# A change to a kernel

A Trainium2 kernel in Tile. Each change is traced through the code before it is run; then its result is given, and at the end why.

## The inputs

From the reference program:

~~~python
D_MODEL = 1024
BATCH = 1
SEQ = 512
DEPTH = 1
MIX_WIDTH = D_MODEL
CONV_WIDTH = MIX_WIDTH // 2
CONV_GROUPS = 8
CONV_K = 3
RET_WIDTH = MIX_WIDTH - CONV_WIDTH
RET_HEADS = 4
RET_HEAD_DIM = RET_WIDTH // RET_HEADS
RET_CHUNK = 128
ROPE_BASE = 10000.0
D_FF = 4 * D_MODEL
NORM_EPS = 1e-6
IN_COLS = 3 * CONV_WIDTH + 4 * RET_WIDTH
HEAD_DIM = 64
N_FOX_HEADS = 8
N_DSA_HEADS = 8
N_IDX_HEADS = 4
IDX_DIM = 64
TOPK_MAX = 256
Q_BLOCK = 128
N_BUCKETS = 32
MAX_DISTANCE = 128
D_FF_2 = 4 * D_MODEL
EPS = 1e-6
FOX_W = N_FOX_HEADS * HEAD_DIM
DSA_W = N_DSA_HEADS * HEAD_DIM
SPLIT_SIZES = [
    FOX_W, FOX_W, FOX_W,
    N_FOX_HEADS,
    DSA_W, DSA_W, DSA_W,
    N_IDX_HEADS * IDX_DIM,
    IDX_DIM,
    N_IDX_HEADS,
    D_MODEL, D_MODEL,
]
D_IN = int(sum(SPLIT_SIZES))
SPLIT_POINTS = [int(v) for v in np.cumsum(SPLIT_SIZES)[:-1]]
_drawn_inputs = setup_inputs
def setup_inputs(seed=0):
    out = dict(first_inputs(seed))
    for name, value in second_inputs(seed + 1).items():
        if name != "x":
            out[name + "_2"] = value
    return out
def setup_inputs(seed=0):
    import zlib
    import numpy as np
    out = dict(_drawn_inputs(seed))
    spreads = {}
    factors = {'ret_norm_g': 2.887,
     'g_norm1_2': 5.156,
     'b_forget_2': 7.234,
     'g_norm2_2': 3.928,
     'g_final_2': 2.906}
    for name, (base, spread) in spreads.items():
        noise = np.random.default_rng([zlib.crc32(name.encode()), seed]).standard_normal(out[name].shape)
        drawn = base * np.exp(spread * noise) if base else spread * noise
        out[name] = __import__('jax').numpy.asarray(drawn.astype(out[name].dtype))
    for name, factor in factors.items():
        out[name] = (out[name] * factor).astype(out[name].dtype)
    return out
~~~

## The kernel

This version passes the check below. Parts that the changes do not touch are left out, as marked.

~~~python
import numpy as np
import concourse.bass as bass
from concourse import mybir
F32 = mybir.dt.float32
F32R = mybir.dt.float32r
AF = mybir.ActivationFunctionType
OP = mybir.AluOpType
AX = mybir.AxisListType
S = 512
D = 1024
NT = S // 128
KT = D // 128
EPS = 1e-6
NEG = -1.0e30
LOWEST = -3.0e38
# ... lines 16 to 21 stand in the diff
for _n, _c in VECS:
    VOFF[_n] = _o
    _o += _c
NV = _o
def weight_groups():
    g = []
    def full(key, w, c0, n, r0=0):
        for j in range(n):
            g.append(((key, j), w, r0, 8, c0 + 256 * j, 256))
    full("rq", "w_in", 1536, 2)
    full("rk", "w_in", 2048, 2)
    full("rv", "w_in", 2560, 2)
    full("rg", "w_in", 3072, 2)
    for half in range(2):
        for key, c0 in (("cc", 512), ("ch", 1024), ("cb", 0)):
            g.append(((key, half), "w_in", 0, 8, c0 + 256 * half, 256))
    full("wo", "w_out", 0, 4)
    for up, down in (((0, 1), 0), ((2,), 1), ((3,), 2), ((), 3)):
        for c in up:
            full("up%d" % c, "w_up", 1024 * c, 4)
        full("dn%d" % down, "w_down", 0, 4, 1024 * down)
    full("qi", "w_in_2", 3080, 1)
    for j in range(2):
        g.append((("qf", j), "w_in_2", 0, 8, 256 * j, 256))
        g.append((("kf", j), "w_in_2", 0, 8, 512 + 256 * j, 256))
        g.append((("vf", j), "w_in_2", 0, 8, 1024 + 256 * j, 256))
    full("qd", "w_in_2", 1544, 2)
    full("kd", "w_in_2", 2056, 2)
    full("vd", "w_in_2", 2568, 2)
    full("gf", "w_in_2", 3404, 4)
    for j in range(2):
        g.append((("bf", j), "w_branch_fox_2", 0, 4, 512 * j, 512))
    full("gd", "w_in_2", 4428, 4)
    for j in range(2):
        g.append((("bd", j), "w_branch_dsa_2", 0, 4, 512 * j, 512))
    full("wo2", "w_out_2", 0, 4)
    for up, down in (((0, 1), 0), ((2,), 1), ((3,), 2), ((), 3)):
        for c in up:
            full("m%d" % c, "w_mlp1_2", 1024 * c, 4)
        for hf in range(2):
            for kk in range(2):
                g.append((("o%d" % down, 2 * hf + kk), "w_mlp2_2", 1024 * down + 512 * kk, 4, 512 * hf, 512))
# ... lines 64 to 66 left out
def laid_out(inp):
    f = {k: np.asarray(v) for k, v in inp.items()}
    out = {}
    x = f["x"].reshape(S, D)
    out["x_t"] = x.T.reshape(KT, 128, S).transpose(1, 0, 2)
    k = shape_constants()
    vecs = np.concatenate([f[n].reshape(-1, 128) for n, _ in VECS], 0).T
    out["consts"] = np.concatenate([vecs] + [k.pop(n) for n in ("k_ident", "k_mask", "k_ind")], 1)
    out.update(k)
    w = np.empty((len(GROUPS), 128, 2048), np.float32)
    for j, (_, name, r0, nk, c0, nc_) in enumerate(GROUPS):
        w[j] = f[name][r0:r0 + 128 * nk, c0:c0 + nc_].reshape(nk, 128, nc_).transpose(1, 0, 2).reshape(128, 2048)
    out["wts"] = w
    sm = np.zeros((8, 128, 128), np.float32)
    wi2 = f["w_in_2"].reshape(8, 128, -1)
    sm[:, :, 0:68] = wi2[:, :, 3336:3404]
    sm[:, :, 96:104] = wi2[:, :, 1536:1544]
    out["wsmall"] = sm.transpose(1, 0, 2)
# ... lines 85 to 88 left out
def shape_constants():
    half = 64
    inv = (1.0 / (10000.0 ** (np.arange(half) / half)).astype(np.float32)).astype(np.float32)
    ang = (np.arange(S, dtype=np.float32)[:, None] * inv[None, :]).astype(np.float32)
# ... lines 93 to 95 left out
    x = np.arange(S)[None, :] - np.arange(128)[:, None]
    dec = []
    for h in range(4):
        g = np.log(1.0 - 2.0 ** (-5.0 - h))
        dec.append(np.where(x >= 0, np.exp(g * np.maximum(x, 0)), 0.0) * 128 ** -0.5)
# ... lines 101 to 113 left out
def dap(ap, off, dims):
    return bass.AP(tensor=ap.tensor, offset=ap.offset + off, ap=dims)
class Kern:
# ... lines 117 to 122 left out
    def S8(self, shape, dt=F32, name="s8t"):
        return self.s8.tile(shape, dt, tag="s8", name=name)
    def act(self, nk, dt, name):
        aps = []
        for t0 in range(0, nk, 4):
            t = self.S8([128, min(4, nk - t0), S], dt, name)
            aps += [t[:, j, :] for j in range(min(4, nk - t0))]
        return aps
    def W5(self, name, dt=F32, n=S):
        return self.wk.tile([128, n], dt, tag="w5", name=name)
    def X4(self, name, n=D):
        return self.wk.tile([128, n], F32, tag="x4", bufs=3, name=name)
    def P(self, tag, name):
        return self.ps.tile([128, S], F32, tag=tag, bufs={"M": 3, "A": 2, "B": 2, "C": 1}[tag], name=name)
    def small(self, n, name):
        return self.sm.tile([128, n], F32, tag="sm", name=name)
# ... lines 139 to 146 left out
    def wdma(self, j):
# ... lines 148 to 150 left out
        if GROUPS[j][0] == ("qi", 0):
            raw = self.S8([128, nk, ncol], F32, "raw")
        else:
            raw = self.wp.tile([128, nk, ncol], F32, tag="raw", bufs=2, name="raw")
        self.nc.sync.dma_start(raw, self.I["wts"][j].rearrange("p (k c) -> p k c", k=nk))
        self.gdma[j] = raw
    def wsplit(self, j, part, parts=2, by_k=False):
# ... lines 158 to 163 left out
        if j not in self.gsplit:
            if GROUPS[j][0] in (("rq", 0), ("qi", 0), ("m0", 0), ("m0", 1)):
                hi, lo = (self.S8([128, nk, ncol], F32R, "wqi") for _ in range(2))
            else:
                hi = self.wp.tile([128, nk, ncol], F32R, tag="whi", bufs=2, name="whi")
                lo = self.wp.tile([128, nk, ncol], F32R, tag="wlo", bufs=2, name="wlo")
            self.gsplit[j] = (hi, lo, set())
        hi, lo, done = self.gsplit[j]
        if (part, parts) in done:
            return
        done.add((part, parts))
        if by_k:
            ks = slice(part * nk // parts, (part + 1) * nk // parts)
            a, b, c = raw[:, ks, :], hi[:, ks, :], lo[:, ks, :]
        else:
            cs = slice(part * ncol // parts, (part + 1) * ncol // parts)
# ... lines 180 to 191 left out
        mm(ps, lh, rh, start=start, stop=False)
        mm(ps, lh, rl, start=False, stop=False)
        mm(ps, ll, rh, start=False, stop=stop)
    def tiles_T(self, cols, xh, xl, ts=slice(0, S), ks=None, part=(True, True), pss=None):
# ... lines 196 to 198 left out
        if pss is None:
            pss = [self.P(self.banks.pop(0) if self.banks else "M" if j < 3 else "C", "mmps")[:, :n]
                   for j in range(len(cols))]
        for k in ks:
            for ps, (hi, lo, m) in zip(pss, cols):
                cs = slice(m * 128, (m + 1) * 128)
# ... lines 205 to 207 left out
    def tile_N(self, ps, hi, lo, i, xh, xl, k0=0, nk=8, start=True, stop=True):
        mm = self.nc.tensor.matmul
        ts = slice(i * 128, (i + 1) * 128)
# ... lines 211 to 260 left out
    def rstd(self, dst, ss, n, width, bias=EPS):
        ms = self.small(width, "ms")
        if isinstance(bias, float):
            self.nc.vector.tensor_scalar(ms, ss, 1.0 / n, bias, op0=OP.mult, op1=OP.add)
        else:
            self.nc.vector.scalar_tensor_tensor(ms, ss, 1.0 / n, bias, op0=OP.mult, op1=OP.add)
        self.nc.gpsimd.tensor_tensor(dst, ms, self.mhalf[:, :width], op=OP.pow)
    def colsum(self, ps1, sq, i):
        self.nc.tensor.matmul(ps1, sq[:, i * 128:(i + 1) * 128], self.ones[:, 0:1], start=True, stop=True)
    def hilo(self, hi, lo, src, scale=None):
        nc = self.nc
        if scale is None:
            nc.scalar.activation(hi, src, AF.Copy)
            nc.vector.tensor_tensor(lo, src, hi.bitcast(F32), op=OP.subtract)
        else:
            nc.scalar.mul(hi, src, scale)
            nc.vector.scalar_tensor_tensor(lo, src, scale, hi.bitcast(F32), op0=OP.mult, op1=OP.subtract)
    def bcast_cols(self, cols, tag, name):
        ps = self.P(tag, name)
        for i in range(cols.shape[1]):
            self.nc.tensor.transpose(ps[:, i * 128:(i + 1) * 128], cols[:, i:i + 1].to_broadcast([128, 128]),
                                     self.ident)
        return ps[:, :128 * cols.shape[1]]
    def norm_apply(self, items):
        nc = self.nc
        last = None
        for hi, lo, src, g, rB, shift in items:
            t = self.W5("na")[:, :src.shape[1]]
            nc.vector.scalar_tensor_tensor(t, src, g, rB, op0=OP.mult, op1=OP.mult)
            nc.scalar.activation(hi, t, AF.Identity, bias=shift)
# ... lines 291 to 295 left out
    def start(self):
# ... lines 297 to 303 left out
        if WARM:
            ps = self.P("A", "wu")
            for _ in range(WARM):
                nc.tensor.matmul(ps[:, :128], self.ones, self.ones, start=True, stop=True)
        C = cp.tile([128, NV + 258], F32, name="C")
        nc.gpsimd.dma_start(C, I["consts"])
        self.V, self.ident = C[:, :NV], C[:, NV:NV + 128]
        self.mask, self.ind = C[:, NV + 128:NV + 256], C[:, NV + 256:NV + 258]
        self.ht = [self.S8([128, 4, S], F32, "hT") for _ in range(2)]
        self.h = [self.ht[k // 4][:, k % 4, :] for k in range(KT)]
        raw, parts = [], []
        for g in range(2):
            raw.append(self.wp.tile([128, 8, 256], F32, tag="raw", bufs=2, name="raw"))
            parts.append(I["wts"][g].rearrange("p (k c) -> p k c", k=8))
            self.gdma[g] = raw[g]
        chunks = ((0, 1), (1, 2), (2, 4), (4, 6), (6, 8))
        for a, b in chunks:
            nc.sync.dma_start(raw[0][:, a:b, :], parts[0][:, a:b, :])
            nc.sync.dma_start(self.ht[a // 4][:, a % 4:a % 4 + b - a, :], I["x_t"][:, a:b, :])
            nc.sync.dma_start(raw[1][:, a:b, :], parts[1][:, a:b, :])
        self.rope = self.S8([128, 2, S], F32, "rope")
        nc.sync.dma_start(self.rope, I["k_rope"].rearrange("p (a s) -> p a s", a=2))
        ssq = self.W5("ssq1")
# ... lines 327 to 329 left out
        def square(k):
            if k == 0:
                nc.scalar.activation(ssq, self.h[k], AF.Square)
            else:
                sq = self.W5("sq1")
                nc.scalar.activation(sq, self.h[k], AF.Square)
                self.later(lambda: nc.vector.tensor_tensor(ssq, sq, ssq, op=OP.add))
        for a, b in chunks:
            for k in range(a, b):
                self.hilo(uh[k], ul[k], self.h[k], self.col("norm1_g", k))
# ... lines 340 to 356 left out
    def stats1(self, ssq):
        nc, cp = self.nc, self.cp
        self.rs, self.rsh = cp.tile([128, 4], F32, name="rs1"), cp.tile([128, 4], F32, name="rsh1")
        ps = self.P("A", "st1")
        for i in range(NT):
# ... lines 362 to 364 left out
    def spread_rstd1(self):
        nc = self.nc
        pb = self.bcast_cols(self.rs, "A", "rB")
        self.rB, self.rBB = self.W5("rB"), self.W5("rBB")
        for a in range(2):
            nc.vector.tensor_tensor(self.rope[:, a, :], pb, self.rope[:, a, :], op=OP.mult)
        nc.scalar.copy(self.rB, pb)
        nc.vector.tensor_tensor(self.rBB, self.rB, self.rB, op=OP.mult)
    def l1_inproj(self, pss0):
# ... lines 374 to 376 left out
        self.rv = self.S8([128, NT, S], F32, "rv")
        self.G = self.S8([128, NT, S], F32, "G")
        self.yh, self.yl = self.act(8, F32R, "yh"), self.act(8, F32R, "yl")
        self.dec = self.S8([128, 4, S], F32, "dec")
        prod, cv = {}, {}
        rg = {}
        def late_loads():
            nc.gpsimd.dma_start(self.dec, self.I["k_dec"].rearrange("p (h s) -> p h s", h=4))
            rg["b"] = self.W5("rgb")
            nc.gpsimd.dma_start(rg["b"], dap(self.I["ret_norm_g"], 0, [[0, 128], [1, S]]))
        def ev_rope(dst):
            def ev(m, ps):
                t1, t2 = self.W5("rp1"), self.W5("rp2")
                nc.scalar.copy(t2[0:64], ps[64:128])
                nc.scalar.copy(t2[64:128], ps[0:64])
                nc.vector.tensor_tensor(t1, ps, cosT, op=OP.mult)
                nc.vector.tensor_tensor(t2, t2, sinT, op=OP.mult)
                nc.vector.tensor_tensor(dst[m], t1, t2, op=OP.add)
# ... lines 395 to 402 left out
        def ev_g(g):
            def ev(b, ps):
                cs = slice(g * 256, (g + 1) * 256)
                for t in range(2):
                    i = 2 * b + t
                    p = ps[:, 256 * t:256 * t + 256]
                    w = self.W5("th", n=256)
                    nc.scalar.activation(w, p, AF.Tanh, scale=self.rsh[:, i:i + 1])
# ... lines 411 to 414 left out
        def ev_cc(j, ps):
            t = self.W5("cp", n=S + 2)
# ... lines 417 to 419 left out
        def ev_ch(j, ps):
            t = prod.pop(j)
            nc.vector.tensor_tensor(t[:, 2:], ps, t[:, 2:], op=OP.mult)
            c = self.W5("cv")
            nc.vector.tensor_scalar(c, t[:, 0:S], self.col("conv_w", j), None, op0=OP.mult)
            nc.vector.scalar_tensor_tensor(c, t[:, 1:S + 1], self.col("conv_w", 4 + j), c, op0=OP.mult, op1=OP.add)
            nc.vector.scalar_tensor_tensor(c, t[:, 2:S + 2], self.col("conv_w", 8 + j), c, op0=OP.mult, op1=OP.add)
# ... lines 427 to 429 left out
        def ev_cb(j, ps):
            y = cv[j]
            nc.vector.tensor_tensor(y, ps, y, op=OP.mult)
            csq[j] = self.W5("csq")
            nc.scalar.activation(csq[j], y, AF.Square)
        def conv_norm(j):
            y = cv.pop(j)
            sq = csq.pop(j)
            pst = self.P("A", "cst")
            for i in range(NT):
# ... lines 440 to 443 left out
            rw = self.W5("crw")
            nc.vector.tensor_copy(rw.rearrange("p (a b) -> p a b", a=8), rs.unsqueeze(2).to_broadcast([128, 8, 64]))
            yield
            pb = self.P("A", "cb")
            for i in range(NT):
                nc.tensor.transpose(pb[:, i * 128:(i + 1) * 128], rw[:, i * 128:(i + 1) * 128], self.ident)
            nc.vector.scalar_tensor_tensor(y, pb, self.col("conv_norm_g", j), y, op0=OP.mult, op1=OP.mult)
            self.hilo(self.yh[j], self.yl[j], y)
            yield
        def ret(h):
            pts = self.S8([128, 1280], F32, "rpt")
            offs, pss, o = [], [], 0
            for j in range(NT):
                w = S - 128 * j
                if j < 3:
                    pf, c = self.P("A" if j < 2 else "B", "rs"), 0
                else:
                    c = 256
                pss.append(pf[:, c:c + w])
                nc.tensor.matmul(pss[j], self.rk[h][:, 128 * j:128 * j + 128], self.rq[h][:, 128 * j:],
                                 start=True, stop=True)
                offs.append(o)
                o += w
            for j in range(NT):
                w = S - 128 * j
                nc.vector.tensor_tensor(pts[:, offs[j]:offs[j] + w], pss[j], self.dec[:, h, :w], op=OP.mult)
            yield
            po = self.P("C", "ro")
            for i in range(NT):
                for j in range(i + 1):
                    c = offs[j] + (i - j) * 128
                    nc.tensor.matmul(po[:, i * 128:(i + 1) * 128], pts[:, c:c + 128],
                                     self.rv[:, j, h * 128:(h + 1) * 128], start=(j == 0), stop=(j == i))
            osb, y = self.W5("ro_sb"), self.W5("ry")
            ss, rs = self.small(4, "rss"), self.small(4, "rrs")
            nc.scalar.activation(osb, po, AF.Square)
            nc.vector.tensor_reduce(ss, osb.rearrange("p (i e) -> p i e", i=NT), axis=AX.X, op=OP.add)
            self.rstd(rs, ss, 128, 4)
            yield
            for i in range(NT):
                cs = slice(i * 128, (i + 1) * 128)
                nc.vector.scalar_tensor_tensor(y[:, cs], po[:, cs], rs[:, i:i + 1],
                                               self.G[:, i, h * 128:(h + 1) * 128], op0=OP.mult, op1=OP.mult)
            yield
            pt = self.P("B", "ryT")
            for i in range(NT):
                nc.tensor.transpose(pt[:, i * 128:(i + 1) * 128], y[:, i * 128:(i + 1) * 128], self.ident)
            self.hilo(self.yh[4 + h], self.yl[4 + h], pt)
# ... lines 492 to 502 left out
        def plan(g, *slots):
            for n in slots:
                side.setdefault(n, []).append(lambda: next(g))
# ... lines 506 to 509 left out
        side.setdefault(5, []).append(late_loads)
        hi, lo = self.group(("rk", 0))
        evq, evk = ev_rope(self.rq), ev_rope(self.rk)
        k0 = self.tiles_T([(hi, lo, 0)], self.uh, self.ul, ks=[0, 1, 2], part=(True, False), pss=[self.P("B", "mmps")])
# ... lines 514 to 517 left out
        k1 = self.tiles_T([(hi, lo, 1)], self.uh, self.ul, pss=[self.P("B", "mmps")])
# ... lines 519 to 528 left out
    def ada_start(self):
        self.cB = self.X4("cB")
        self.nc.gpsimd.dma_start(self.cB, dap(self.I["c_2"], 0, [[0, 128], [1, D]]))
# ... lines 532 to 534 left out
    def ada_load(self, j):
        if j < 48:
            self.adaw[j] = self.X4("adaw")
            self.nc.gpsimd.dma_start(self.adaw[j], self.I["w_ada_t"][j])
    def ada_step(self):
# ... lines 540 to 544 left out
        w = self.adaw.pop(j)
        self.nc.vector.scalar_tensor_tensor(w, w, 1.0, self.cB, op0=OP.mult, op1=OP.mult,
                                            accum_out=self.adac[:, j:j + 1])
# ... lines 548 to 565 left out
    def l1_outproj(self, tails):
        nc = self.nc
        self.u2h, self.u2l = self.act(KT, F32R, "u2h"), self.act(KT, F32R, "u2l")
        self.ssq = self.W5("ssq")
        def ev(m, ps):
            h = self.h[m]
            nc.vector.tensor_tensor(h, ps, h, op=OP.add)
            self.hilo(self.u2h[m], self.u2l[m], h, self.col("norm2_g", m))
            if m == 0:
                nc.scalar.activation(self.ssq, h, AF.Square)
            else:
                sq = self.W5("sq")
# ... lines 578 to 583 left out
        p0 = self.tiles_T(c0, self.yh, self.yl, ks=early[:3], part=(True, False))
# ... lines 585 to 588 left out
        self.tiles_T(c0, self.yh, self.yl, ks=early[3:], part=(False, False), pss=p0)
# ... lines 590 to 592 left out
        self.tiles_T(c1, self.yh, self.yl, ks=early[:2], part=(True, False), pss=p1)
        for g in tails:
            next(g)
        self.tiles_T(c1, self.yh, self.yl, ks=early[2:4], part=(False, False), pss=p1)
        self.tiles_T(c0, self.yh, self.yl, ks=[2, 3], part=(False, True), pss=p0)
# ... lines 598 to 601 left out
        self.tiles_T(c1, self.yh, self.yl, ks=early[4:] + [2, 3], part=(False, True), pss=p1)
        self.pend = lambda: [ev(2 + m, p1[m]) for m in range(2)]
        for g in (2, 3):
            for u in self.units_T(("wo", g), self.yh, self.yl, ev, 2 * g):
                self.unit(u)
        self.dump("yT", self.yh)
    def l1_rstd2(self):
        nc = self.nc
        self.r2B = self.W5("r2B")
        ps = self.P("A", "r2ps")
        nc.tensor.matmul(ps, self.ones, self.ssq, start=True, stop=True)
        t = self.W5("r2t")
        nc.vector.tensor_scalar(t, ps, 1.0 / D, EPS, op0=OP.mult, op1=OP.add)
        nc.vector.reciprocal(self.r2B, t)
    def up_evac(self, hh, hl, by=None):
        nc = self.nc
        def ev(m, ps, ts=slice(0, S)):
            r = self.W5("relu")[:, :ts.stop - ts.start]
# ... lines 620 to 633 left out
    def l1_down(self, c, store, acc):
        nc = self.nc
        hh, hl = store[c]
        def ev(m, ps, ts=slice(0, S)):
            h = self.h[m]
            if c == 0:
                nc.scalar.copy(acc[m], ps)
# ... lines 641 to 649 left out
        if c == 3:
            self.sqs = self.S8([128, 2, S], F32, "sqs")
        ng = 2 if c == 3 else 4
        return [u for g in range(ng) for u in self.units_T(("dn%d" % c, g), hh, hl, ev, 2 * g)]
    def squares(self, m, h):
        nc = self.nc
        t = self.X4("sqn").rearrange("p (w c) -> p w c", w=2) if m else None
        d = t if m else self.sqs
        nc.scalar.activation(d[:, 0], h, AF.Square)
        nc.scalar.activation(d[:, 1], h, AF.Square, scale=self.col("final_norm_g", m))
        if m:
            self.later(lambda: nc.vector.tensor_tensor(self.sqs, t, self.sqs, op=OP.add))
    def l1_mlp(self):
# ... lines 663 to 678 left out
        for n, f in enumerate((lambda: up(0, skip=1), lambda: up(1), lambda: dn(0), lambda: up(2), lambda: dn(1),
                               lambda: up(3, by=self.r2B), lambda: dn(2), lambda: dn(3))):
            for j, u in enumerate(f()):
# ... lines 682 to 688 left out
                if n == 6 and j == 1:
                    self.wdma(GIDX["qi", 0])
                if n == 6 and j in (5, 7):
                    self.wsplit(GIDX["qi", 0], (j - 5) // 2)
                self.unit(u, fill=self.ada_step)
        self.hd3 = store[3]
    def boundary(self):
# ... lines 696 to 699 left out
        TS = [slice(0, 256), slice(256, 512)]
# ... lines 701 to 707 left out
        def ev(m, th):
            ts = TS[th]
            sq = self.W5("sqh").rearrange("p (w c) -> p w c", w=2)
# ... lines 711 to 713 left out
            nc.scalar.activation(sq[:, 1], h, AF.Square, scale=fg[:, m:m + 1])
            self.later(lambda: nc.vector.tensor_tensor(self.sqs[:, :, ts], sq, self.sqs[:, :, ts], op=OP.add))
        def stats(th):
            ps = self.P("A", "bst")
# ... lines 718 to 723 left out
            nc.vector.tensor_scalar(em, ps[:, 0:2], EPS / D, EPS * EPS, op0=OP.mult, op1=OP.add)
            self.rstd(r1[th], ps[:, 2:4], D, 2, bias=em)
            self.rstd(rf[th], ps[:, 0:2], D, 2)
        def spread(th):
            pb[th] = self.bcast_cols(r1[th], "B", "r1B")
        def apply(th, ks):
            ts = TS[th]
            self.norm_apply([(uh[k][:, ts], ul[k][:, ts], self.h[k][:, ts], self.cg1[:, k:k + 1], pb[th],
                              self.ada[:, k:k + 1]) for k in ks])
        def split(key):
            for p in range(2):
                self.wsplit(GIDX[key], p)
        self.group(("dn3", 2))
        for m in (4, 5):
            mm(m, 0)
        self.flush()
        split(("dn3", 3))
        ev(4, 0)
        ev(5, 0)
        self.wdma(GIDX["qf", 0])
        for m in (6, 7):
            mm(m, 0)
            ev(m, 0)
        self.later()
        mm(4, 1)
        stats(0)
        ev(4, 1)
        mm(5, 1)
        spread(0)
        ev(5, 1)
        apply(0, range(0, 4))
        mm(6, 1)
        ev(6, 1)
        apply(0, range(4, 5))
        mm(7, 1)
        ev(7, 1)
        self.later()
# ... lines 761 to 768 stand in the diff
                nc.scalar.copy(self.qi[:, m, TS[th]], pss[1 + m])
        p0 = self.tiles_T(cols, uh, ul, TS[0], ks=[0, 1, 2, 3], part=(True, False))
        stats(1)
        apply(0, range(7, 8))
        self.tiles_T(cols, uh, ul, TS[0], ks=[4, 5, 6], part=(False, False), pss=p0)
        spread(1)
        self.tiles_T(cols, uh, ul, TS[0], ks=[7], part=(False, True), pss=p0)
        apply(1, range(KT))
        first_evac(0, p0)
        p1 = self.tiles_T(cols, uh, ul, TS[1], pss=[self.P(t, "mmps")[:, :256] for t in "CAB"])
        split(("qf", 0))
        def rest():
            first_evac(1, p1)
            nc.vector.tensor_copy(self.kk[0:64], self.sf[0:64])
            nc.vector.tensor_copy(self.kk[64:128], self.sf[0:64])
        self.pend = rest
        self.rfs = rf
        self.dump("h2", self.h)
    def final_norm1(self):
        nc = self.nc
        pf = self.P("B", "rfBp")
        for th in range(2):
            for i in range(2):
                nc.tensor.transpose(pf[:, (2 * th + i) * 128:(2 * th + i + 1) * 128],
                                    self.rfs[th][:, i:i + 1].to_broadcast([128, 128]), self.ident)
        for k in range(KT):
            nc.vector.scalar_tensor_tensor(self.h[k], self.h[k], self.col("final_norm_g", k), pf,
                                           op0=OP.mult, op1=OP.mult)
            nc.gpsimd.dma_start(self.x1d[k], self.h[k])
            if k % 2:
                yield
        self.dump("x1", self.h)
    def l2_small_load(self):
        nc = self.nc
        t = self.S8([128, 2, 8, 128], F32R, "shi")
        self.shi, self.slo = t[:, 0], t[:, 1]
        r = self.X4("sraw").rearrange("p (k c) -> p k c", k=8)
# ... lines 806 to 808 left out
    def l2_forget(self):
        nc, I = self.nc, self.I
        sf = self.sf
        bf = self.bf
        R = slice(96, 104)
        z, a, m = self.W5("fz"), self.W5("fa"), self.W5("fm")
        nc.vector.tensor_scalar(z[R], sf[R], bf[R], None, op0=OP.add)
        nc.vector.tensor_scalar(m[R], z[R], 0.0, None, op0=OP.min)
        nc.scalar.activation(a[R], z[R], AF.Abs)
        nc.scalar.activation(a[R], a[R], AF.Exp, scale=-1.0)
        nc.scalar.activation(a[R], a[R], AF.Ln, bias=1.0)
        nc.vector.tensor_tensor(m[R], m[R], a[R], op=OP.subtract)
        fF = self.W5("fF")
        nc.gpsimd.memset(fF, 0.0)
        nc.vector.memset(z[R], 1.0)
        nc.vector.tensor_tensor_scan(fF[R], z[R], m[R], 0.0, op0=OP.mult, op1=OP.add)
        nc.vector.tensor_scalar(a[R], fF[R], -1.0, None, op0=OP.mult)
        nc.gpsimd.dma_start(self.fd, a[R])
        yield
        pw = self.P("A", "wiT")
        for i in range(NT):
            nc.tensor.transpose(pw[:, i * 128:(i + 1) * 128], sf[:, i * 128:(i + 1) * 128], self.ident)
        self.wi = self.l2.tile([128, NT, 4], F32, tag="wi", name="wi")
        nc.vector.tensor_scalar(self.wi, pw.rearrange("p (i c) -> p i c", i=NT)[:, :, 64:68], 0.5, None, op0=OP.mult)
        yield
        pF = self.P("A", "FT")
        for i in range(NT):
            nc.tensor.transpose(pF[:, i * 128:(i + 1) * 128], fF[:, i * 128:(i + 1) * 128], self.ident)
        self.Ft = self.l2.tile([128, NT, 8], F32, tag="Ft", name="Ft")
        nc.vector.tensor_copy(self.Ft, pF.rearrange("p (i c) -> p i c", i=NT)[:, :, 96:104])
        yield
    def bias_load(self):
# ... lines 841 to 843 left out
        self.oh = self.X4("oh", n=640)
        nc.gpsimd.dma_start(self.oh[0:32], I["k_onehot"])
        self.bf = self.l2.tile([128, 1], F32, tag="bf", name="bf")
        nc.gpsimd.dma_start(self.bf[96:104], dap(I["b_forget_2"], 0, [[1, 8], [1, 1]]))
    def bias_table(self):
        nc = self.nc
        t = self.X4("rbt", n=640)
        for c0, n in ((0, 512), (512, 128)):
            p = self.P("A", "rbp")
            nc.tensor.matmul(p[0:8, :n], self.rb, self.oh[0:32, c0:c0 + n], start=True, stop=True)
            nc.vector.tensor_copy(t[0:8, c0:c0 + n], p[0:8, :n])
        nc.gpsimd.dma_start(self.bd, t[0:8])
    def l2_select(self):
        nc = self.nc
        self.sel = self.S8([128, 3, S], F32, "sel")
        for i in (3, 2, 1):
            W = 128 * (i + 1)
            isc = self.W5("isc")
            for hd in range(4):
                R = slice(64 * (hd % 2), 64 * (hd % 2) + 64)
                ps = self.P("A", "ips")
                nc.tensor.matmul(ps[:, :W], self.qi[R, hd // 2, i * 128:(i + 1) * 128], self.kk[R, :W],
                                 start=True, stop=True)
                r = self.W5("ir")
                nc.scalar.activation(r[:, :W], ps[:, :W], AF.Relu, scale=0.125)
                if hd == 0:
                    nc.vector.tensor_scalar(isc[:, :W], r[:, :W], self.wi[:, i, 0:1], None, op0=OP.mult)
                else:
                    nc.vector.scalar_tensor_tensor(isc[:, :W], r[:, :W], self.wi[:, i, hd:hd + 1], isc[:, :W],
                                                   op0=OP.mult, op1=OP.add)
                yield
            nc.vector.tensor_tensor(isc[:, W - 128:W], isc[:, W - 128:W], self.mask, op=OP.add)
            wkt = self.W5("topk")
            src = isc
            for r in range(16):
                m8 = self.sm.tile([128, 8], F32, tag="m8", bufs=2, name="m8")
                nc.vector.max(m8, src[:, :W])
                nc.vector.match_replace(wkt[:, :W], m8, src[:, :W], LOWEST)
                src = wkt
                yield
            s = self.sel[:, i - 1, :W]
            nc.vector.tensor_tensor(s, isc[:, :W], wkt[:, :W], op=OP.is_gt)
            nc.vector.tensor_scalar(s, s, -NEG, NEG, op0=OP.mult, op1=OP.add)
            yield
    def heads(self, kind, order):
        nc = self.nc
        units = []
        q, k = self.act(4, F32, "q" + kind), self.act(4, F32, "k" + kind)
        v = self.S8([128, NT, S], F32, "v" + kind)
        self.qkv[kind] = (q, k, v)
        def evq(m, ps):
            nc.scalar.mul(q[m], ps, 0.125)
        def evk(m, ps):
            nc.scalar.copy(k[m], ps)
        def evv(g):
            return lambda b, ps: nc.scalar.copy(v[:, 2 * b:2 * b + 2, g * 256:(g + 1) * 256],
                                                ps.rearrange("p (t c) -> p t c", t=2))
        for o in order:
            g = int(o[1])
            if o[0] == "v":
                units += self.units_N(("v" + kind, g), self.uh, self.ul, evv(g))
            else:
                units += self.units_T((o[0] + kind, g), self.uh, self.ul, evq if o[0] == "q" else evk, 2 * g)
        return units
    def gate_units(self, kind):
        g = self.gates[kind] = self.act(KT, F32, "g" + kind)
        ev = lambda m, ps: self.nc.scalar.activation(g[m], ps, AF.Tanh, scale=0.5)
        return [u for j in range(4) for u in self.units_T(("g" + kind, j), self.uh, self.ul, ev, 2 * j)]
    def yacts(self, kind):
        self.y[kind] = (self.act(4, F32R, "y%sh" % kind), self.act(4, F32R, "y%sl" % kind))
    def l2_mix(self):
        nc = self.nc
        units = self.heads("f", ["q0", "k0", "v0", "q1", "k1", "v1"])
        units += self.heads("d", ["q0", "q1", "k0", "k1", "v0", "v1"])
        units += self.gate_units("f")
        self.yacts("f")
        def ev_bf(m, ps):
            g = self.gates["f"][m]
            nc.vector.scalar_tensor_tensor(g, g, 1.0, ps, op0=OP.add, op1=OP.mult)
        for j in range(2):
            units += self.units_T(("bf", j), *self.y["f"], ev_bf, 4 * j)
        units += self.gate_units("d")
        self.yacts("d")
        at = Attention(self)
        fn, fg, sel = self.final_norm1(), self.l2_forget(), self.l2_select()
        step = lambda g, n: sum(1 for _ in zip(range(n), g))
        n0, credit, selecting = 6, 0.0, True
# ... lines 931 to 937 stand in the diff
            def front(n=n, tick=tick):
                if n in (1, 4):
                    step(fg, 1)
                if tick:
                    at.front()
            def fill(n=n, tick=tick):
                nonlocal selecting
                if n == 0:
                    step(fg, 1)
                if n == n0 - 3:
                    at.bias(0)
                if n < 4:
# ... lines 950 to 959 stand in the diff
            at.chain_a()
            at.chain_b()
    def l2_merge(self):
        nc = self.nc
        self.mh, self.ml = self.act(KT, F32R, "mh"), self.act(KT, F32R, "ml")
        self.x2 = self.act(KT, F32, "x2")
        def ev(m, ps):
            t = self.W5("br")
            nc.vector.scalar_tensor_tensor(t, self.gates["d"][m], 1.0, ps, op0=OP.add, op1=OP.mult)
            nc.vector.tensor_tensor(t, t, self.gates["f"][m], op=OP.add)
            self.hilo(self.mh[m], self.ml[m], t)
        k = 0
        self.banks = list("AABBMMMCAA")
        for j in range(2):
            for u in self.units_T(("bd", j), *self.y["d"], ev, 4 * j):
                self.unit(u)
                nc.gpsimd.dma_start(self.x2[k], self.x1d[k])
                k += 1
    def l2_wout(self):
        nc = self.nc
        self.sqc = self.W5("sqc")
        TS = [slice(0, 256), slice(256, 512)]
        pss, r, pb = {}, {}, {}
        def ev(m, ps):
            x = self.x2[m]
            nc.vector.scalar_tensor_tensor(x, ps, self.gh[:, m:m + 1], x, op0=OP.mult, op1=OP.add)
            if m == 0:
                nc.scalar.activation(self.sqc, x, AF.Square)
            else:
                s = self.W5("sq2")
                nc.scalar.activation(s, x, AF.Square)
                self.later(lambda: nc.vector.tensor_tensor(self.sqc, s, self.sqc, op=OP.add))
        def evh(m, th):
            ts = TS[th]
            x = self.x2[m][:, ts]
            q = self.W5("sqh")[:, :256]
            nc.vector.scalar_tensor_tensor(x, pss[m][:, ts], self.gh[:, m:m + 1], x, op0=OP.mult, op1=OP.add)
# ... lines 997 to 1003 left out
        def stats(th):
            ps = self.P("A", "nst")
# ... lines 1006 to 1009 left out
        def spread(th):
            pb[th] = self.bcast_cols(r[th], "B", "r2Bp")
# ... lines 1012 to 1084 left out
    def x2_natural(self):
        nc = self.nc
        self.x2n = [self.S8([128, 2, D], F32, "x2n") for _ in range(2)]
        for i in range(NT):
            for hf in range(2):
                ps = self.P("AB"[hf], "x2T")
                for j in range(4):
                    nc.tensor.transpose(ps[:, j * 128:(j + 1) * 128], self.x2[4 * hf + j][:, i * 128:(i + 1) * 128],
                                        self.ident)
                nc.scalar.copy(self.x2n[i // 2][:, i % 2, hf * 512:(hf + 1) * 512], ps)
            yield
        self.gB = self.S8([128, 2, D], F32, "gB")
        nc.gpsimd.dma_start(self.gB[:, 1, :], dap(self.I["g_final_2"], 0, [[0, 128], [1, D]]))
        for hf in range(2):
            nc.scalar.copy(self.gB[:, 0, hf * 512:(hf + 1) * 512],
                           self.bcast_cols(self.ada[:, 40 + 4 * hf:44 + 4 * hf], "AB"[hf], "g2p"))
        yield
    def l2_down(self, c, store):
# ... lines 1103 to 1108 left out
        for hf in range(2):
            cs = slice(hf * 512, (hf + 1) * 512)
            pss = {}
            def make(kk, i, hf=hf, cs=cs, pss=pss):
                key = ("o%d" % c, 2 * hf + kk)
                halves = last and hf == 1 and i == NT - 1
                def residual(ps, cs, acc):
                    n = cs.stop - cs.start
                    t = self.W5("dt")[:, :n]
# ... lines 1118 to 1120 left out
                    if last:
                        nc.scalar.activation(t, x, AF.Square, accum_out=self.ssf[:, acc:acc + 1])
                def ev():
                    if kk == 0 or halves:
# ... lines 1125 to 1130 left out
                def mm():
                    hi, lo = self.group(key)
                    if kk == 0:
                        pss[i] = [self.P(t, "dn")[:, :256] for t in "MC"] if halves else self.P("AB"[i // 2], "dn")
                    if not halves:
                        self.tile_N(pss[i], hi, lo, i, hh, hl, 4 * kk, 4, start=(kk == 0), stop=(kk == 1))
                        return ev
                    for b in range(2):
                        bs = slice(256 * b, 256 * b + 256)
                        self.tile_N(pss[i][b], hi[:, :, bs], lo[:, :, bs], i, hh, hl, 4 * kk, 4, start=(kk == 0),
                                    stop=(kk == 1))
                        if kk == 1:
# ... lines 1143 to 1146 left out
                            residual(pss[i][b], slice(cs.start + 256 * b, cs.start + 256 * b + 256), 3 * i + 1 + b)
# ... lines 1148 to 1150 left out
            units += [make(kk, i) for kk in range(2) for i in range(NT)]
        return units
    def scaled(self, i, part):
# ... lines 1154 to 1158 left out
        final = i == NT - 1
# ... lines 1160 to 1165 left out
            nc.vector.tensor_tensor(x[:, 512:768], x[:, 512:768], g[:, 512:768], op=OP.mult)
            return
        ms, r = self.small(1, "ms"), self.small(1, "fr")
        nc.vector.scalar_tensor_tensor(ms, ss[:, part:part + 1], 1.0 / D, base, op0=OP.mult, op1=OP.add)
        nc.gpsimd.tensor_tensor(r, ms, self.mhalf[:, 0:1], op=OP.pow)
        of = self.out.rearrange("b s d -> (b s) d")[i * 128:(i + 1) * 128, :]
        if final:
            nc.vector.tensor_tensor(x[:, 768:], x[:, 768:], g[:, 768:], op=OP.mult)
            nc.vector.tensor_scalar(x[:, 512:], x[:, 512:], r, None, op0=OP.mult)
            nc.sync.dma_start(of[:, 512:], x[:, 512:])
            nc.scalar.mul(x[:, :512], x[:, :512], r)
            nc.scalar.dma_start(of[:, :512], x[:, :512])
            return
        (nc.vector if i == NT - 2 else nc.gpsimd).tensor_tensor(x[:, 512:], x[:, 512:], g[:, 512:], op=OP.mult)
        def end():
            nc.vector.tensor_scalar(x[:, 512:], x[:, 512:], r, None, op0=OP.mult)
            nc.scalar.mul(x[:, :512], x[:, :512], r)
            nc.sync.dma_start(of, x)
        self.later(end)
    def l2_mlp(self, store):
        up = lambda c, **k: self.mlp_up("m%d", c, self.uh, self.ul, store, **k)
        dn = lambda c: self.l2_down(c, store)
        xn = self.x2_natural()
        for n, f in enumerate((lambda: up(0, skip=2), lambda: up(1), lambda: dn(0), lambda: up(2), lambda: dn(1),
                               lambda: up(3), lambda: dn(2), lambda: dn(3))):
            for j, u in enumerate(f()):
                if n == 0 and j < 4:
                    next(xn)
                if n == 1 and j == 0:
                    next(xn)
                self.unit(u)
        self.flush()
    def build(self, upto=99):
        tc = self.tc
        from contextlib import ExitStack
        with ExitStack() as st:
            P = lambda name, bufs, **kw: st.enter_context(tc.tile_pool(name=name, bufs=bufs, **kw))
# ... lines 1203 to 1209 stand in the diff
            self.x1d = [dr.tile([128, S], F32, name="x1d%d" % k) for k in range(KT)]
            self.fd = dr.tile([8, S], F32, name="fd")
            self.bd = dr.tile([8, 640], F32, name="bd")
            self.ps = P("ps", 1, space=bass.MemoryType.PSUM)
            st.enter_context(tc.manual_schedule())
            p0 = self.start()
            tails = self.l1_inproj(p0)
            if upto < 1:
                return
            self.l1_outproj(tails)
            self.l1_mlp()
            self.boundary()
            if upto < 3:
                return
            self.l2_mix()
            self.l2_merge()
            store = self.l2_wout()
            if upto < 4:
                return
            self.l2_mlp(store)
# ... lines 1230 to 1264 stand in the diff
            else:
                m = K.mask if i == 0 else K.sel[:, i - 1, :W]
                nc.vector.tensor_tensor(d, bh[:, W - 1::-1], m, op=OP.add)
    def front(self):
        nc, K, n = self.nc, self.K, self.n
# ... lines 1270 to 1285 stand in the diff
            po = K.P("C", "po")
            for j in range(NT):
                for par in range(2):
                    h = 2 * a + par
                    nc.tensor.matmul(po[64 * par:64 * par + 64, j * 128:], v[:, j, h * 64:(h + 1) * 64],
                                     self.PT[kind, h][:, j, j * 128:], start=(j == 0), stop=(j == NT - 1),
                                     skip_group_check=True)
            yh, yl = K.y[kind]
# ... lines 1294 to 1342 stand in the diff
        "final_norm_g", "c_2", "w_ada_2", "b_ada_2", "g_norm1_2", "w_in_2", "b_forget_2", "rel_bias_2",
        "w_branch_fox_2", "w_branch_dsa_2", "w_out_2", "g_norm2_2", "w_mlp1_2", "w_mlp2_2", "g_final_2"]
def kernel(**inputs):
    import concourse.bacc as bacc
    import concourse.tile as tile
    from concourse.bass_utils import run_bass_kernel_spmd
    nc = bacc.Bacc("TRN2", target_bir_lowering=False, num_devices=1)
    arrays = laid_out({n: inputs[n] for n in _INS})
    I = {n: nc.dram_tensor(n, a.shape, mybir.dt.from_np(a.dtype), kind="ExternalInput").ap()
         for n, a in arrays.items()}
    out = nc.dram_tensor("out_0", N_OUT, F32, kind="ExternalOutput").ap()
    with tile.TileContext(nc) as tc:
        Kern(nc, tc, I, out).build()
    r = run_bass_kernel_spmd(nc, [arrays], core_ids=[0])
    return r.results[0]["out_0"]
~~~

## The check

Each version is built for the chip and then run in the instruction-level simulator with its race detector on. The run must end, and the outputs must be finite and agree with the reference within bounds. A version can fail by a data race, a semaphore race, a deadlock, NaN or inf, wrong values, a read of memory that it has not written, or a refusal by the build. The simulator fills memory that was never written with NaN and refuses most reads of bytes that still belong to an earlier tile. Tile gives a tile its slot at its first write; tiles of one tag take their slots in the order in which the code first writes them, while other ready work may be reordered; a deadlock over slots is found when the kernel is built.

## Change 1, to the kernel above

~~~diff
--- before.py
+++ after.py
@@ -16,6 +16,7 @@
 N_OUT = (1, S, D)
 LAG = 3
 WARM = 10
+RATE = (0.52, 0.8)
 VECS = [("norm1_g", 8), ("conv_w", 12), ("conv_norm_g", 4), ("norm2_g", 8), ("final_norm_g", 8),
         ("g_norm1_2", 8), ("g_norm2_2", 8), ("b_ada_2", 48)]
 VOFF, _o = {}, 0
@@ -761,8 +762,9 @@
         apply(0, range(5, 7))
         qg = self.gsplit[GIDX["qi", 0]]
         cols = [(self.shi, self.slo, 0), (qg[0], qg[1], 0), (qg[0], qg[1], 1)]
-        self.qi = self.S8([128, 2, S], F32, "qi")
-        self.kk, self.sf = self.W5("kk"), self.W5("sf")
+        qi = self.S8([128, 3, S], F32, "qi")
+        self.qi, self.kk = qi[:, 0:2], qi[:, 2]
+        self.sf = self.W5("sf")
         def first_evac(th, pss):
             nc.scalar.copy(self.sf[:, TS[th]], pss[0])
             for m in range(2):
@@ -931,7 +933,7 @@
         for n, u in enumerate(units):
             tick = False
             if n >= n0:
-                credit += (0.5 if u[2] else 1.0) * (0.7 if selecting else 1.0)
+                credit += (0.5 if u[2] else 1.0) * (RATE[0] if selecting else RATE[1])
                 if credit >= 0.99:
                     credit -= 1.0
                     tick = True
@@ -950,10 +952,12 @@
                     step(fn, 1)
                 if n >= 1 and selecting:
                     selecting = step(sel, 2 if n < 4 or tick else 3) > 0
-                if selecting and at.n == 15:
+                    if not selecting: print('SELDONE',n,at.n)
+                if selecting and at.n == 11:
                     step(sel, 1000)
                     selecting = False
             self.unit(u, front, fill=fill, chain=at if tick else None)
+        print('END',at.n,len(at.ticks),selecting)
         self.flush()
         while not at.done():
             at.front()
@@ -1203,7 +1207,7 @@
             self.cp = P("const", 1)
             self.s8 = P("s8", 16)
             self.wp = P("wts", 1)
-            self.wk = P("work", 7)
+            self.wk = P("work", 8)
             self.sm = P("small", 8)
             self.l2 = P("l2", 1)
             dr = P("dram", 1, space=bass.MemoryType.DRAM)
@@ -1230,35 +1234,39 @@
 class Attention:
     def __init__(self, K):
         self.K, self.nc = K, K.nc
-        self.ticks = [(kind, h, ii) for kind in "fd" for h in range(8) for ii in ((3, 0), (2, 1))]
+        self.ticks = [(kind, a, ii) for kind in "fd" for a in range(4) for ii in ((3,), (2,), (1, 0))]
         self.n = 0
         self.lg, self.bh, self.PT, self.qk = {}, {}, {}, {}
         self.pv_at, self.yev = {}, None
     def done(self):
         return self.n > len(self.ticks) + 1
     def bias(self, t):
-        if t >= len(self.ticks) or t % 2:
+        if t >= len(self.ticks) or t % 3:
             return
-        kind, h, _ = self.ticks[t]
-        bh = self.K.W5("bh")
-        if kind == "f":
-            self.nc.sync.dma_start(bh, dap(self.K.fd, h * S, [[0, 128], [1, S]]))
-        else:
-            self.nc.sync.dma_start(bh, dap(self.K.bd, h * 640, [[1, 128], [1, S]]))
-        self.bh[t // 2] = bh
+        kind, a, _ = self.ticks[t]
+        for h in (2 * a, 2 * a + 1):
+            bh = self.bh[kind, h] = self.K.W5("bh")
+            if kind == "f":
+                self.nc.sync.dma_start(bh, dap(self.K.fd, h * S, [[0, 128], [1, S]]))
+            else:
+                self.nc.sync.dma_start(bh, dap(self.K.bd, h * 640, [[1, 128], [1, S]]))
+    def parts(self, t):
+        _, a, ii = self.ticks[t]
+        r = []
+        for par in range(2):
+            o = 0
+            for i in ii:
+                r.append((2 * a + par, i, S * par + o, o, 128 * (i + 1)))
+                o += 128 * (i + 1)
+        return r
     def prep(self, t):
         if t >= len(self.ticks):
             return
         nc, K = self.nc, self.K
-        kind, h, ii = self.ticks[t]
-        bh = self.bh[t // 2]
-        lg = K.X4("lg", n=640)
-        self.lg[t] = lg
-        o = 0
-        for i in ii:
-            W = 128 * (i + 1)
-            d = lg[:, o:o + W]
-            o += W
+        kind = self.ticks[t][0]
+        lg = self.lg[t] = K.X4("lg")
+        for h, i, o, _, W in self.parts(t):
+            d, bh = lg[:, o:o + W], self.bh[kind, h]
             if kind == "f":
                 nc.scalar.activation(d, bh[:, :W], AF.Identity, bias=K.Ft[:, i, h:h + 1])
                 nc.gpsimd.tensor_tensor(d[:, W - 128:], d[:, W - 128:], K.mask, op=OP.add)
@@ -1270,16 +1278,17 @@
         if n == 0:
             self.prep(0)
         if n < len(self.ticks):
-            kind, h, ii = self.ticks[n]
+            kind, a, ii = self.ticks[n]
             q, k, _ = K.qkv[kind]
-            R = slice(64 * (h % 2), 64 * (h % 2) + 64)
-            self.qk[n] = []
+            self.qk[n] = [K.P("A", "qk") for _ in range(2)]
+            o = 0
             for i in ii:
                 W = 128 * (i + 1)
-                ps = K.P("A", "qk")
-                nc.tensor.matmul(ps[:, :W], q[h // 2][R, i * 128:(i + 1) * 128], k[h // 2][R, :W],
-                                 start=True, stop=True)
-                self.qk[n].append(ps)
+                for par in range(2):
+                    R = slice(64 * par, 64 * par + 64)
+                    nc.tensor.matmul(self.qk[n][par][:, o:o + W], q[a][R, i * 128:(i + 1) * 128], k[a][R, :W],
+                                     start=True, stop=True)
+                o += W
         if n - 2 in self.pv_at:
             kind, a = self.pv_at.pop(n - 2)
             v = K.qkv[kind][2]
@@ -1294,49 +1303,46 @@
             self.yev = lambda: K.hilo(yh[a], yl[a], po)
         self.tev = []
         if 0 <= n - 1 < len(self.ticks):
-            kind, h, ii = self.ticks[n - 1]
+            kind, a, ii = self.ticks[n - 1]
             lg = self.lg.pop(n - 1)
-            if (kind, h) not in self.PT:
-                self.PT[kind, h] = K.S8([128, NT, S], F32, "PT")
-            o = 0
-            for i in ii:
-                pt = K.P("B", "ptT")
+            if ii[0] == 3:
+                for h in (2 * a, 2 * a + 1):
+                    self.PT[kind, h] = K.S8([128, NT, S], F32, "PT")
+            pts = [K.P("B", "ptT") for _ in range(2)]
+            for h, i, o, b, W in self.parts(n - 1):
+                pt = pts[h % 2]
                 for j in range(i + 1):
-                    nc.tensor.transpose(pt[:, j * 128:(j + 1) * 128], lg[:, o + j * 128:o + (j + 1) * 128], K.ident)
-                o += 128 * (i + 1)
+                    nc.tensor.transpose(pt[:, b + j * 128:b + (j + 1) * 128], lg[:, o + j * 128:o + (j + 1) * 128],
+                                        K.ident)
                 self.tev.append((self.PT[kind, h][:, 0:i + 1, i * 128:(i + 1) * 128],
-                                 pt[:, :128 * (i + 1)].rearrange("p (j c) -> p j c", c=128)))
-            if h % 2 and ii[0] == 2:
-                self.pv_at[n - 1] = (kind, h // 2)
+                                 pt[:, b:b + W].rearrange("p (j c) -> p j c", c=128)))
+            if ii[0] == 1:
+                self.pv_at[n - 1] = (kind, a)
     def chain_a(self):
         nc, K, n = self.nc, self.K, self.n
-        self.bias(n + 2)
-        parts = []
+        self.now = []
         if n < len(self.ticks):
-            lg = self.lg[n]
-            o = 0
-            for i, ps in zip(self.ticks[n][2], self.qk.pop(n)):
-                W = 128 * (i + 1)
-                st = K.sm.tile([128, 4], F32, tag="st", bufs=6, name="st")
-                parts.append((lg[:, o:o + W], ps[:, :W], st))
-                o += W
-        for d, ps, st in parts:
+            lg, qk = self.lg[n], self.qk.pop(n)
+            for h, i, o, b, W in self.parts(n):
+                st = K.sm.tile([128, 4], F32, tag="st", bufs=8, name="st")
+                self.now.append((lg[:, o:o + W], qk[h % 2][:, b:b + W], st))
+        for d, ps, st in self.now:
             nc.vector.tensor_tensor_reduce(out=d, in0=ps, in1=d, op0=OP.add, op1=OP.max, scale=1.0, scalar=LOWEST,
                                            accum_out=st[:, 0:1])
             nc.vector.tensor_scalar(st[:, 1:2], st[:, 0:1], -1.0, None, op0=OP.mult)
-        for d, ps, st in parts:
+        for d, ps, st in self.now:
             nc.scalar.activation(d, d, AF.Exp, bias=st[:, 1:2], accum_out=st[:, 2:3])
-        self.parts = parts
     def chain_b(self):
-        nc, K, n, parts = self.nc, self.K, self.n, self.parts
+        nc, K, n = self.nc, self.K, self.n
         for j, (dst, src) in enumerate(self.tev):
-            (nc.scalar.copy if j == 0 else nc.vector.tensor_copy)(dst, src)
+            (nc.scalar.copy if j % 2 == 0 else nc.vector.tensor_copy)(dst, src)
         if self.yev:
             self.yev()
             self.yev = None
-        for d, ps, st in parts:
+        for d, ps, st in self.now:
             nc.vector.reciprocal(st[:, 3:4], st[:, 2:3])
             nc.vector.tensor_scalar(d, d, st[:, 3:4], None, op0=OP.mult)
+        self.bias(n + 2)
         self.prep(n + 1)
         self.n += 1
 _INS = ["x", "norm1_g", "w_in", "conv_w", "conv_norm_g", "ret_norm_g", "w_out", "norm2_g", "w_up", "w_down",
~~~

### Trace

1. The hunks in order.
- `RATE` is new, and `credit` uses 0.52 or 0.8, so ticks come more slowly.
- `kk` moves from tag w5 into slice 2 of the s8 tile `qi`, now [128,3,S].
- The forced end of `sel` moves from `at.n == 15` to 11, and two prints are added.
- Pool `work` goes from 7 to 8 slots, which touches tag w5 only, since x4 has `bufs=3`.
- `ticks` becomes 24 entries (kind, a, ii), each over a pair of heads.
- `bias` loads two `bh` tiles (w5) at t % 3 == 0.
- `parts` is new, and `lg` (x4) widens from 640 to 1024.
- `front` takes two A tiles for `qk` and two B tiles for `ptT`, and opens two `PT` tiles (s8) together.
- `st` gets 8 slots, and `bias(n + 2)` moves from `chain_a` to `chain_b`.

2. Space and `qi`. An s8 slot already holds [128,4,512] fp32, 8 KiB; the new `qi` needs 6 KiB. The extra w5 slot is 514 × 4 = 2056 bytes plus padding. x4 slots were already 4 KiB. The total cannot be formed from the printed lines. `kk` is written by the two copies in `rest` over partitions 0:64 and 64:128, all 512 columns, before `l2_select` reads `self.kk[R, :W]` from step n >= 1. `qi` already lived through selection, so no s8 tile is held longer.

3. Offsets from `parts`. For ii=(3,): (h0,3,0,0,512) and (h1,3,512,0,512). For (2,): o=0 and 512, W=384. For (1,0): h0 gets (i=1,o=0,W=256) and (i=0,o=256,W=128); h1 gets o=512 and 768, with b=0 and 256. The highest column of `lg` is 1024. In `front` the qk matmul writes `[par][:, o:o + W]` with o=0, then 256, which equals b. `chain_a` reads `qk[h % 2][:, b:b + W]`, exactly the written columns. Unwritten columns of `lg`, 384:512 and 896:1024, fall outside every part.

4. Row tiles. Do the K=64 matmuls at rows 0:64 and 64:128 meet in one bank? The Trainium skill, PSUM — Partial Sum Buffer, states that different row tiles may not write one bank at the same time. par 0 always writes `qk[n][0]` and par 1 always `qk[n][1]`, two live tiles and so two banks. The second `start=True` in a bank at tick (1,0) clears bits, not data, and nothing accumulates afterwards. A slot reused from `ips` is ordered by its release. No conflict arises.

5. Transposes and `PT`. At tick (1,0), `pts[0]` takes columns 0:256 and 256:384, under 512. `tev` copies write `PT[:, 0:i+1, i*128:(i+1)*128]` for i=3,2,1,0, which covers `PT[:, j, j*128:]` for each j, the region the `po` matmul reads. `pv_at[2]` is set in front(3); chain_b(3) does the copies; front(4) pops n−2=2. The last is `pv_at[23]`, popped in front(25); `done` needs n > 25, so it runs. With four entries, j=0,1 read `pts[0]` on ScalarE and VectorE, and j=2,3 read `pts[1]` likewise. This is a same-bank pair of two engines within one tile, which Tile serializes. `st` needs at most 4 tiles per tick against 8 slots.

6. Bias order. `at.bias(0)` runs at unit 3, before prep(0) in front(0). chain_b(1) calls bias(3), and chain_b(2) calls prep(3), which finds both keys. chain_b(10) loads ("d",0), ("d",1); chain_b(19) loads the last pair. The source `fd` is written by `step(fg, 1)` at n == 0. The call of `bias_table` that writes `bd` is among the lines left out.

7. Selection against the first d tick. Tick 12 is the first of kind d; prep(12) runs in chain_b(11) and reads `K.sel[:, 2]`. Is the drain early enough? During the unit of tick 11, `at.n` is 11 until chain_b ends. The body of `unit` is left out. `at.n` first equals 11 after chain_b(10), so any fill after that drains `sel`. The old pair was 15 for first d tick 16, the same distance of one. Selection has 3 × 21 = 63 yields, and at least 2 steps per unit from n=1 ends it by about unit 32. `step` also returns early, so the forced drain may never be needed.

8. Tick rate against producers. The flag `u[2]` and the sizes of units are built in lines left out. With two units per group, the list runs: f heads 0–11, d heads 12–23, gate f 24–31, bf from 32. The bf units read `y["f"]`, whose last write is `hilo` in chain_b(13), so 14 ticks must precede them. The old code needed ticks 0..17, 18 ticks at rate 0.7: 25.7 credit units. The new code needs 14 at 0.52: 26.9 units if selection ran throughout. After selection the rates are 1.0 and 0.8: 18 against 17.5 units. With two units per group only 26 units lie between n0=6 and 32. Let s be the credit weight earned while selecting. The old total needed is s + (18 − 0.7s) = 18 + 0.3s. The new total is s + (14 − 0.52s)/0.8 = 17.5 + 0.35s. These are equal at s=10, and at s=20 the new one is later by 0.5 unit. The margin is close and the printed lines do not settle it. Fewer ticks also give more `sel` steps of 3, which ends selection a little sooner.

9. Tick 3 reads q[1], k[1] of group 0, tick 6 reads group 1. Tick 6 needs about 7/0.52 = 13 units after n0, long after q1 and k1. The d ticks start later still, and `bd` units in `l2_merge` follow the `while not at.done()` loop, which writes all of `y["d"]`.

10. Slots of w5. While chain_b(1) loads the next pair, prep(2) still has to read the old pair, so four `bh` are live, against two before. `kk` left the tag and one slot was added, which gives back two. During selection the live set is four `bh`, `isc`, `wkt` or `ir`, and early on `sf`, `fF`. `sf` is last read at unit 1 and `fF` at unit 4, before tick 1. That is at most 4 + 3 = 7 of 8 slots.

11. Slots of s8, 16. The PT pair opens in front(3a+1). The earlier pair is last read in front(3a+1) too, by the `po` matmuls, which are written above the transposes, and the new pair is first written in chain_b. Before the change one new PT opened at that same point. So the peak stays two PT held plus new ones waiting only on matmuls already written. Slower ticks hold q, k, v of kind f longer: uh/ul 4, qi, sel, f 3, d 3, PT 2, y 2 give 16, with `shi` and `ht` released early. Gate f needs two more, and takes them from `qi` and released q, k. Whether the timing fits depends on unit counts left out; a slot cycle at build is possible but not shown.

12. Weighing. Indices, banks and write-before-read orders in the rewritten attention all close. No printed line gives a certain fault. Two risks remain, both set by the new rates: a slot deadlock on s8, and a bf unit reading `y["f"]` before chain_b(13). The riskiest new access is the paired qk matmul from two row tiles, closed by `[K.P("A", "qk") for _ in range(2)]` indexed by par. The prints change nothing on the chip. The forecast is a pass, with moderate confidence.

Verdict before the run: it passes the check (chance of passing: 57 in 100).

### Result

The version read memory that it had not written, or went out of bounds.

~~~text
RuntimeError: Attempt to read data for sbuf tensor ydh_4591 (id: 448) accessed memory that's potentially conflicting with
  - PT_6547 (line 125, 
~~~

## Trying a fix

The message says that a read of `ydh_4591` met bytes that still belong to a `PT` tile; it is cut after `PT_6547 (line 125,`. Both names come from tag s8. In `front`, the lambda `self.yev = lambda: K.hilo(yh[a], yl[a], po)` looks up `a` only when `chain_b` calls it. Change 1 then rebinds `a` in the same function with `kind, a, ii = self.ticks[n - 1]`; the old line bound `h`. For kind d the `po` of pairs 0, 1, 2 is popped in front(16), front(19), front(22), where tick n-1 belongs to pairs 1, 2, 3. Pair 3 in front(25) has no such tick and keeps 3. So `yh[0]` is never written, and the bd units read it. Kind f writes all four, rotated by one, hence silently wrong. The lambda must keep the pair of its own `po`; binding it there mends both kinds. `yh`, `yl` and `po` are not rebound.

~~~diff
--- before.py
+++ after.py
@@ -1301,5 +1301,5 @@
                                      skip_group_check=True)
             yh, yl = K.y[kind]
-            self.yev = lambda: K.hilo(yh[a], yl[a], po)
+            self.yev = lambda a=a: K.hilo(yh[a], yl[a], po)
         self.tev = []
         if 0 <= n - 1 < len(self.ticks):
~~~

The default argument fixes the pair when the lambda is made, so kind f and kind d each write pairs 0 to 3 once, the last in chain_b(13) and chain_b(25). No tile, slot or instruction is added, and the first write of each y tile keeps its place. The bf units came through before the reported read, which speaks for their order. What remains is a value error or a late race that the stopped run hid; the recounted offsets make either unlikely. Chance of passing: 90 in 100.

The patched version passed the check.

The patched version passes, which confirms that each `hilo` needs the pair popped for its own `po`; the patched version was not run on a chip. The patch cures the fault in both kinds, adds no order and gives up no part of the change. The first try says "the bd units read it", but how those units read rests on left-out lines, so that reader is only likely. No other printed lambda shows the same slip. The prints stay in the kernel.

## Why change 1 failed

The rule is Python's: a lambda reads a free variable when it is called, not when it is created. `front` creates this one and `chain_b` calls it. Before the change `a` had one assignment in `front`, at the pop, and the later line unpacked into `kind, h, ii`, so the late lookup did no harm. A chip would be harmed too (not run), since it would multiply stale bytes and misplaced heads.

The trace in hindsight. Step 9 is false where it says the drain loop "writes all of `y["d"]`". It assumed that each `hilo` goes to the slice popped from `pv_at`. Step 5 followed the pops in front(4) and front(25) but stopped at the `po` matmul and never evaluated `yh[a]` at the time of the call. Step 1 did not note that `h` became `a` in the line that unpacks `self.ticks[n - 1]`, in the same hunk as the lambda. Running front(4) to its end gives a = 1 for pair 0.

Step 12's "No printed line gives a certain fault" is therefore wrong. So is its claim that write-before-read orders "all close". Step 8 names chain_b(13) as the last write of `y["f"]`, which holds, but before the patch that write landed in slice 0. Neither risk named in step 12 appeared: the kernel built without a slot deadlock, and the patched version passes with the rates 0.52 and 0.8 unchanged.

To carry over. When a change renames a variable or adds an assignment inside a function that stores a lambda for later, check every name the lambda reads for a new assignment between its creation and its call. Then list which output slices get written on each trip, the last included.
